# A change to a kernel

A Trainium2 kernel in raw Bass for eight cores. Each change is traced through the code before it is run; then its result is given, and at the end why.

## The inputs

From the reference program:

~~~python
D_MODEL = 1024
BATCH = 1
SEQ = 512
DEPTH = 2
N_MIXERS = 2
HEAD_DIM = 64
N_HEADS = D_MODEL // HEAD_DIM
DILATED_GROUPS = ((128, 1), (512, 4), (2048, 16))
N_GROUPS = len(DILATED_GROUPS)
ROPE_THETA = 500000.0
ROPE_DIM = HEAD_DIM // 4
BLK = 64
CONV_WIDTH = 3
FFN_HIDDEN = -(-8 * D_MODEL // (3 * 256)) * 256
NORM_EPS = 1e-6
NEG_INF = -1e30
kernel_name = "hybrid_dilated_attn_shortconv_adaln_encoder"
_drawn_inputs = setup_inputs
def setup_inputs(seed: int = 0) -> dict:
    key = jax.random.key(seed)
    ks = jax.random.split(key, 16)
    D, F = D_MODEL, FFN_HIDDEN
    n_a = (DEPTH + N_MIXERS - 1) // N_MIXERS
    n_b = DEPTH // N_MIXERS
    nrm = lambda k, shape, fan: jax.random.normal(k, shape, jnp.float32) * (fan ** -0.5)
    return {
        "x": jax.random.normal(ks[0], (BATCH, SEQ, D), jnp.float32),
        "c": jax.random.normal(ks[1], (BATCH, D), jnp.float32),
        "attn_w_qkv": nrm(ks[2], (n_a, D, N_GROUPS * 3 * D), D),
        "attn_w_o": nrm(ks[3], (n_a, D, D), D),
        "conv_w_in": nrm(ks[4], (n_b, D, 3 * D), D),
        "conv_w": nrm(ks[5], (n_b, CONV_WIDTH, D), CONV_WIDTH),
        "conv_w_out": nrm(ks[6], (n_b, D, D), D),
        "ada_w": nrm(ks[7], (DEPTH, D, 6 * D), D),
        "ada_b": 0.02 * jax.random.normal(ks[8], (DEPTH, 6 * D), jnp.float32),
        "norm_mix_g": 1.0 + 0.02 * jax.random.normal(ks[9], (DEPTH, D), jnp.float32),
        "norm_ffn_g": 1.0 + 0.02 * jax.random.normal(ks[10], (DEPTH, D), jnp.float32),
        "ffn_w_in": nrm(ks[11], (DEPTH, D, 2 * F), D),
        "ffn_w_out": nrm(ks[12], (DEPTH, F, D), F),
        "final_g": 1.0 + 0.02 * jax.random.normal(ks[13], (D,), jnp.float32),
    }
def setup_inputs(seed=0):
    import zlib
    import numpy as np
    out = dict(_drawn_inputs(seed))
    spreads = {}
    factors = {'norm_ffn_g': 2.885, 'norm_mix_g': 3.16, 'final_g': 2.779}
    for name, (base, spread) in spreads.items():
        noise = np.random.default_rng([zlib.crc32(name.encode()), seed]).standard_normal(out[name].shape)
        drawn = base * np.exp(spread * noise) if base else spread * noise
        out[name] = __import__('jax').numpy.asarray(drawn.astype(out[name].dtype))
    for name, factor in factors.items():
        out[name] = (out[name] * factor).astype(out[name].dtype)
    return out
~~~

## The kernel

This version passes the check below. Parts that the changes do not touch are left out, as marked.

~~~python
from contextlib import ExitStack
import numpy as np
import concourse.bass as bass
from concourse import mybir
F32 = mybir.dt.float32
F32R = mybir.dt.float32r
ALU = mybir.AluOpType
ACT = mybir.ActivationFunctionType
AXIS = mybir.AxisListType
P = 128
CORES = 8
D = 1024
S = 512
KT = D // P
F = 2816
FT = F // P
DH = 64
HEADS = D // DH
GROUPS = 3
EPS = 1e-6
SCALE = DH ** -0.5
NEG = -1e30
OWN = S // CORES
T = OWN + 2
REACH = 64
DILATION = (1, 4, 16)
GROUP_ORDER = (1, 2, 0)
CLASSES = 4
PER = S // CLASSES
ROWS = P // CLASSES
FROM, NQ = 16, 17
TQ = CLASSES * NQ
W0 = CLASSES * 49
CHUNK0 = W0 // 2
LEFT = CLASSES * FROM + 1
OWNED = slice(CLASSES * FROM, CLASSES * FROM + TQ)
KLEN = {1: S, 2: S, 0: W0}
KCOL = {1: 0, 2: S, 0: 2 * S}
KEYS = 2 * S + W0
SCOL = {1: 0, 2: PER, 0: 2 * PER}
SCORES = 2 * PER + W0
QUARTERS = 4
QF = D // QUARTERS
SLAB = KT * QF
HALF = D // 2
QHEADS = HEADS // QUARTERS
RING, RING_MORE = 6, 5
LATER_ORDER = (10, 0, 1, 6, 7, 8, 9, 2, 3, 4, 5)
HI1, HI2 = 3, 2
ARING = 6
HEAD_SLOTS = (2, 3, 4, 5)
JOBS = 12
FIRST_JOBS = 2
JOB_VEC = (1, 0, 2, 3, 4, 5, 7, 6, 8, 9, 10, 11)
QUARTER_SLABS = (("Q", 1), ("Q", 2), ("Q", 0), ("V", 0), ("K", 1), ("K", 0), ("K", 2))
VALUE_SLABS = (("V", 1), ("V", 2))
TILES = (("Q", 1, 0), ("Q", 2, 0), ("Q", 0, 0), ("QT", 0, 0), ("V", 0, 0),
         *(("K", g, pair) for g in (1, 0, 2) for pair in (0, 1)))
NT = len(TILES)
def qkv_stream():
    order = []
    for q in range(QUARTERS):
        order += [(what, g, q) for what, g in QUARTER_SLABS]
        if q:
            order += [(what, g, q - 1) for what, g in VALUE_SLABS]
    return order + [(what, g, QUARTERS - 1) for what, g in VALUE_SLABS]
STREAM = qkv_stream()
SLAB_OF = {slab: n for n, slab in enumerate(STREAM)}
QKV_SLABS = len(STREAM)
QKV_TILES = QUARTERS * NT
WO = QKV_SLABS
PAIRS = FT // 2
FFN_IN0 = WO + QUARTERS
FFN_OUT0 = FFN_IN0 + FT
CONV_IN = FFN_OUT0 + PAIRS
CONV_OUT = CONV_IN + 3 * QUARTERS
FFN_IN1 = CONV_OUT + QUARTERS
FFN_OUT1 = FFN_IN1 + FT
SLABS = FFN_OUT1 + PAIRS
SPLITS = [n for n in range(CONV_OUT) if n >= QKV_SLABS or STREAM[n][:2] not in VALUE_SLABS]
SPLIT_NO = {n: i for i, n in enumerate(SPLITS)}
QKV_SPLITS = QUARTERS * len(QUARTER_SLABS)
JOINED = CONV_OUT + len(LATER_ORDER)
FILLS = ([(WO + 2 * i, WO + 2 * i + 1) for i in range(2)] + [(n, n + 1) for n in range(FFN_IN0, FFN_OUT0, 2)]
# ... lines 85 to 87 left out
FILL_OF = {n: f for f, slabs in enumerate(FILLS) for n in slabs}
FILL_BANKS = 3
HT_BANK = (3, 6)
DOWN_BANK = 4
NORM_BANK = 6
SBANK, PTBANK, YBANK, OBANKS = 2, 4, 5, (7, 6)
XBANK = 4
SPREADS = ((1, 2), (3, 4))
SPREAD_BANKS = ((2, 3, 4, 5), (0, 1, 2, 3))
SH1, SC1, G1, SH2, SC2, G2 = (KT * n for n in range(6))
L1 = 6 * KT
GATES = (G1, G2, L1 + G1, L1 + G2, None)
SLOT_CHUNKS = (2, 2, 2, 1, 2, 2, 2, 2, 2, 2, 1)
CHUNKS = [divmod(c, KT) for c in range(JOBS * KT)]
CHUNK_SLOT = [slot for slot, n in enumerate(SLOT_CHUNKS * QUARTERS) for _ in range(n)]
CHUNK_LAG = 3
HEAD_CHUNKS = FIRST_JOBS * KT
assert len(CHUNK_SLOT) + HEAD_CHUNKS == len(CHUNKS)
def tile_slab(j):
    q, i = divmod(j, NT)
    what, g, _ = TILES[i]
    return SLAB_OF[what[0], g, q]
def first_tile(n):
    return min(j for j in range(QKV_TILES) if tile_slab(j) == n)
def last_tile(n):
    if n >= QKV_SLABS:
        return QKV_TILES + n - QKV_SLABS + 1
    return max(j for j in range(QKV_TILES) if tile_slab(j) == n and TILES[j % NT][0] != "QT") + 1
def buffers(slabs, slot_of):
    slot, before, uses, last, count = {}, {}, {}, {}, {}
    for i, n in enumerate(slabs):
        k = slot[n] = slot_of(i, n)
        before[n] = last.get(k)
        last[k] = n
        uses[n] = count[k] = count.get(k, 0) + 1
    return slot, before, uses
def raw_slot(i, n):
    if n < QKV_SLABS:
        return n % RING
    if n < JOINED:
        return LATER_ORDER[(n - QKV_SLABS) % len(LATER_ORDER)]
    turn = (JOINED - QKV_SLABS) % len(LATER_ORDER)
    spare = range(RING + RING_MORE, RING + RING_MORE + HI1 + HI2)
    longer = (*spare, *LATER_ORDER[turn:], *LATER_ORDER[:turn])
    return longer[(n - JOINED) % len(longer)]
def hi_slot(i, n):
    return i % HI1 if n < QKV_SLABS else (i - QKV_SPLITS) % (HI1 + HI2)
RAW_SLOT, RAW_BEFORE, RAW_USE = buffers(range(SLABS), raw_slot)
HI_SLOT, HI_BEFORE, _ = buffers(SPLITS, hi_slot)
def chunk_buffers():
    slots, before, uses, last, count = [], [], [], {}, {}
    for c in range(JOBS * KT):
        slot = c % (ARING + 2 * len(HEAD_SLOTS)) if c < HEAD_CHUNKS else (c - HEAD_CHUNKS) % ARING
        slots.append(slot)
        before.append(last.get(slot))
        last[slot] = c
        count[slot] = count.get(slot, 0) + 1
        uses.append(count[slot])
    return slots, before, uses
ADA_SLOT, ADA_BEFORE, ADA_USE = chunk_buffers()
def head_chunks(slot):
    own = [ARING + 2 * HEAD_SLOTS.index(slot) + i for i in range(2)]
    return max(c for c in range(HEAD_CHUNKS) if ADA_SLOT[c] in own) + 1
def attention_slots():
    at = {name: {} for name in "STYO"}
    for q in range(QUARTERS):
        base, last = (q + 1) * NT, q == QUARTERS - 1
        for i, slot in enumerate((0, 2)):
            at["S"].setdefault(base + slot, []).append(2 * q + i)
        for i, slot in enumerate((1, 2, 3, 4) if last else (1, 2, 4, 5)):
            at["T"].setdefault(base + slot, []).append(QHEADS * q + i)
        for i in range(2 * KT):
            at["Y"].setdefault(base + (5 if last else 6) + i // 4, []).append(2 * KT * q + i)
        at["O"].setdefault(base + (9 if last else NT), []).extend((2 * q, 2 * q + 1))
    return at
AT = attention_slots()
SLOTS = max(AT["O"]) + 1
def split_slots():
    highs, j = {}, 0
    for i, n in enumerate(SPLITS[2:QKV_SPLITS], 2):
        j = max(j, first_tile(SPLITS[i - 2]))
        if HI_BEFORE[n] is not None:
            j = max(j, last_tile(HI_BEFORE[n]))
        highs.setdefault(j, []).append(n)
    for i in range(HI1):
        highs.setdefault(QKV_TILES + 3 + 2 * i, []).append(WO + i)
    return highs
HIGHS_AT = split_slots()
SPREAD_SLOT = QKV_TILES
def encoder(nc, xT, xown, cb, wstream, adaw, adab, gains, convw, masks, rope, ident, edges, yout):
    with ExitStack() as ctx:
        at = [(nc.sbuf_base + 63) // 64 * 64]
        def sb(name, shape, dt=F32):
            t = nc.alloc_sbuf_tensor_at(name, shape, dt, offset=at[0])
            at[0] += (4 * int(np.prod(shape[1:])) + 63) // 64 * 64
            return t
        def sem(name):
            return ctx.enter_context(nc.semaphore(name))
# ... lines 186 to 195 left out
        K = sb("keys", [P, 2, KEYS])
        PT = sb("probs_t", [P, CLASSES, 2, QHEADS, NQ])
# ... lines 198 to 201 left out
        ada_at = at[0]
        aring = sb("ada_ring", [P, ARING, D])
        cond = sb("cond", [P, D])
        y_at = at[0]
# ... lines 206 to 215 left out
        a_in = sb("act_parts", [P, KT, 2 * T], F32R)
        modv = sb("mod", [P, JOBS * KT])
        bias = sb("ada_bias", [P, JOBS * KT])
        gain = sb("gains", [P, 5 * KT])
        aff = sb("mod_gain", [P, 4 * KT])
# ... lines 221 to 237 left out
        assert at[0] <= rot_end
        raw2, wlo2 = [], []
        for i, a in enumerate((h_at, h_at + 4 * SLAB, h_at + 8 * SLAB, h_at + 12 * SLAB, ada_at,
                               whi1_at, whi1_at + 4 * SLAB, whi1_at + 8 * SLAB, tok_at, tok_at + 4 * SLAB)):
            at[0] = a
            raw2.append(sb(f"w_raw_more{i}", [P, SLAB]))
            at[0] = a
            if i < RING_MORE:
                wlo2.append(sb(f"w_lo_more{i}", [P, SLAB], F32R))
        at[0] = k_at
        xall = sb("x_all", [P, KT, S])
        assert at[0] <= k_end
        at[0] = tok_at
        sqall = sb("squares_all", [P, KT, S])
        at[0] = y_at
        stdall = sb("rms_all", [P, 2, S])
        ones = sb("ones", [P, P])
        assert at[0] <= rope_at
        at[0] = tok_at
        whi2 = sb("w_hi_more", [P, HI2, SLAB], F32R)
        assert at[0] <= k_at
        at[0] = ada_at + 4 * SLAB
        gates1 = sb("gates_by_token", [T, 3, D])
        gates2 = sb("gates_by_token_2", [T, 2, D])
        assert at[0] <= y_at
        at[0] = y_at
        hid = sb("hidden_parts", [P, FT, 2 * T], F32R)
        hidtok = sb("hidden_by_token", [T, 2, QF])
        gate = sb("gate", [T, QF])
        both = sb("gate_up", [T, HALF])
        assert at[0] <= rope_at
        at[0] = y_at
        hid_full = sb("hidden", [P, FT, OWN])
        at[0] = rope_at
        x = sb("x_own", [T, D])
        xn = sb("x_normed", [T, D])
        assert at[0] <= rot_end
        at[0] = k_at
        gated = sb("gated", [T, D])
        low_rows = sb("low_rows", [T, D])
        hT = sb("h_transposed", [P, KT, T])
        y_in = sb("conv_y", [P, KT, OWN])
        btok = sb("conv_b", [T, QF])
        cuT = sb("conv_cu_t", [P, 2, T])
        z = sb("conv_z", [P, 2, OWN])
        ctok_at = at[0]
        ctok = sb("conv_c", [T, QF])
        cutok = sb("conv_cu", [T, QF])
        assert at[0] <= k_end
        at[0] = ctok_at
        gu_low = sb("gate_up_low", [T, HALF])
        ps = ctx.enter_context(nc.psum_tensor("ps", [P, 8, 512], F32))
        flat = ps[:, :, :].rearrange("p b n -> p (b n)")
        raw_in = [sem(f"raw_in{i}") for i in range(RING + RING_MORE + HI1 + HI2)]
        ada_in = [sem(f"ada_in{i}") for i in range(ARING + 2 * len(HEAD_SLOTS))]
        x_in = [sem(f"x_in{i}") for i in range(4)]
        xown_in = sem("xown_in")
        small_in = sem("small_in")
        ident_in = sem("ident_in")
        tables_in = sem("tables_in")
        cond_ready = sem("cond_ready")
        setup = sem("setup")
        zeroed = sem("zeroed")
        mod_ready = sem("mod_ready")
        sqall_ready = sem("sqall_ready")
        ssqall_ready = sem("ssqall_ready")
        stdall_ready = sem("stdall_ready")
        xnall_ready = sem("xnall_ready")
        gain_ready = sem("gain_ready")
        hall_ready = sem("hall_ready")
        xt_done = sem("xt_done")
        xt_ready = sem("xt_ready")
        hhi_ready = sem("hhi_ready")
        hlo_dve = sem("hlo_dve")
        hi_ready = sem("hi_ready")
        lo_ready = sem("lo_ready")
        tile_done = sem("tile_done")
        q_copied = sem("q_copied")
        qk_read = sem("qk_read")
        qk_ready = sem("qk_ready")
        v_ready = sem("v_ready")
        s_done = sem("s_done")
        s_read = sem("s_read")
        exp_done = sem("exp_done")
        prob_ready = sem("prob_ready")
        pt_done = sem("pt_done")
        pt_ready = sem("pt_ready")
        y_done = sem("y_done")
        y_ready = sem("y_ready")
        pv_done = sem("pv_done")
        o_hi = sem("o_hi")
        o_ready = sem("o_ready")
        spread_done = sem("spread_done")
        gb_ready = sem("gb_ready")
        link_dve = sem("link_dve")
        low_ready = sem("low_ready")
        gu_low_ready = sem("gu_low_ready")
        both_ready = sem("both_ready")
        gate_ready = sem("gate_ready")
        hidtok_ready = sem("hidtok_ready")
        ht_done = sem("ht_done")
        hid_hi = sem("hid_hi")
        hid_lo = sem("hid_lo")
        c_ready = sem("c_ready")
        cu_ready = sem("cu_ready")
        b_ready = sem("b_ready")
        cut_ready = sem("cut_ready")
        cu_turned = sem("cu_turned")
        b_turned = sem("b_turned")
        y_made = sem("y_made")
        x_read = sem("x_read")
# ... lines 349 to 355 left out
        h_hi = sem("h_hi_ready")
        h_ready = sem("h_ready")
        fin_ready = sem("fin_ready")
        out_done = sem("out_done")
        down_half = sem("down_half")
        tile_read = []
        for j in range(QKV_TILES):
            q, i = divmod(j, NT)
            what, g, _ = TILES[i]
            if what == "Q":
                tile_read.append((q_copied, GROUPS * q + i + 1))
            elif what == "V":
                tile_read.append((v_ready, q + 1))
            else:
                turned = sum(kind in ("QT", "K") for kind, _, _ in TILES[:i + 1])
                tile_read.append((qk_read, (1 + 2 * GROUPS) * q + turned))
        QK_QUARTER = 1 + 2 * GROUPS
        counts = {s_: 0 for s_ in ("x", "hid", "both", "cu", "b")}
        sems = {"x": x_read, "hid": hidtok_ready, "both": both_ready, "cu": cu_ready, "b": b_ready}
        fill_read = []
        for slabs in FILLS:
            n = slabs[0]
            if n < FFN_IN0 or CONV_OUT <= n < FFN_IN1:
                if n == CONV_OUT:
                    counts["x"] += 2
                what = "x"
            elif n < FFN_OUT0:
                what = "hid"
            elif n >= FFN_IN1:
                what = "both"
            else:
                what = "cu" if len(slabs) == 2 else "b"
            counts[what] += 1
            fill_read.append((sems[what], counts[what]))
        def hi(n, cols):
            i = HI_SLOT[n]
            return whi1[:, i, cols] if i < HI1 else whi2[:, i - HI1, cols]
        def lo(n, cols):
            i = RAW_SLOT[n]
            return wlo1[:, i, cols] if i < RING else wlo2[i - RING][:, cols]
        def raw(n, cols):
            i = RAW_SLOT[n]
            return raw1[:, i, cols] if i < RING else raw2[i - RING][:, cols]
        def ada(c):
            i = ADA_SLOT[c]
            if i < ARING:
                return aring[:, i, :]
            slot, a = divmod(i - ARING, 2)
            return raw1[:, HEAD_SLOTS[slot], a * D:a * D + D]
        def gate_rows(v, rows, cols):
            return gates1[rows, v, cols] if v < 3 else gates2[rows, v - 3, cols]
        def by_class(t):
            return t.rearrange("p (i r) -> p r i", r=CLASSES)
        def split(n):
            return n in SPLIT_NO
        def half(i):
            return slice(DH * i, DH * i + DH)
        def cols_of(i):
            return slice(HALF * i, HALF * i + HALF)
        ALL = slice(0, SLAB)
        WIDE, NARROW = slice(0, T), slice(0, OWN)
        block = ctx.enter_context(nc.Block())
        @block.sync
        def _(sp):
            def load_slab(n):
                slot = RAW_SLOT[n]
                before = RAW_BEFORE[n]
                if before is not None and (before >= QKV_SLABS or split(before)):
                    sp.wait_ge(tile_done, last_tile(before))
                elif before is not None:
                    sp.wait_ge(pv_done, QHEADS * (STREAM[before][2] + 1))
                elif slot in HEAD_SLOTS:
                    sp.wait_ge(mod_ready, head_chunks(slot))
                elif RING <= slot < RING + RING_MORE - 1:
                    sp.wait_ge(tile_done, QKV_TILES)
                elif slot == RING + RING_MORE - 1:
                    sp.wait_ge(mod_ready, JOBS * KT)
                elif slot >= RING + RING_MORE:
                    sp.wait_ge(tile_done, last_tile(CONV_OUT - 1))
                sp.dma_start(raw(n, ALL), wstream[n]).then_inc(raw_in[slot], 16)
            def load_chunk(c):
                if ADA_BEFORE[c] is not None:
                    sp.wait_ge(mod_ready, ADA_BEFORE[c] + 1)
                sp.dma_start(ada(c), adaw[CHUNKS[c]]).then_inc(ada_in[ADA_SLOT[c]], 16)
            sp.dma_start(cond[:, :], cb).then_inc(small_in, 16)
            sp.dma_start(bias[:, :], adab).then_inc(small_in, 16)
            sp.dma_start(gain[:, :], gains).then_inc(small_in, 16)
            sp.dma_start(idn[:, :], ident).then_inc(ident_in, 16)
            for i in range(4):
                sp.dma_start(xall[:, 2 * i:2 * i + 2, :], xT[:, 2 * i:2 * i + 2, :]).then_inc(x_in[i], 16)
            for c in range(HEAD_CHUNKS):
                load_chunk(c)
            load_slab(0)
            load_slab(1)
            for dst, src in ((cosT, rope[0]), (sinT, rope[1]), (mask, masks), (cw, convw), (edge, edges)):
                sp.dma_start(dst[:, :], src).then_inc(tables_in, 16)
            c = 0
            for n in range(2, SLABS):
                load_slab(n)
                while c < len(CHUNK_SLOT) and tile_slab(CHUNK_SLOT[c]) <= n - CHUNK_LAG:
                    load_chunk(HEAD_CHUNKS + c)
                    c += 1
                if n == WO + 2:
                    sp.wait_ge(qk_ready, QUARTERS * QK_QUARTER)
                    sp.dma_start(x[:, :], xown).then_inc(xown_in, 16)
            for i in range(2):
                sp.wait_ge(fin_ready, i + 1)
                sp.dma_start(yout[:, cols_of(i)], xn[NARROW, cols_of(i)]).then_inc(out_done, 16)
            sp.wait_ge(out_done, 32)
        @block.scalar
        def _(act):
            highs_done = [0]
            def highs(upto):
                for n in range(highs_done[0], min(upto + 1, CONV_OUT)):
                    highs_done[0] = n + 1
                    if not split(n):
                        continue
                    if HI_BEFORE[n] is not None:
                        act.wait_ge(tile_done, last_tile(HI_BEFORE[n]))
                    elif HI_SLOT[n] >= HI1:
                        act.wait_ge(y_done, 2 * KT * QUARTERS)
                    act.wait_ge(raw_in[RAW_SLOT[n]], 16 * RAW_USE[n])
                    nc.scalar.copy(hi(n, ALL), raw(n, ALL)).then_inc(hi_ready, 1)
            act.wait_ge(small_in, 48)
            nc.scalar.activation(cond[:, :], cond[:, :], ACT.Silu).then_inc(cond_ready, 1)
            for k in range(KT):
                act.wait_ge(x_in[k // 2], 16)
                nc.scalar.activation(sqall[:, k, :], xall[:, k, :], ACT.Square).then_inc(sqall_ready, 1)
            act.wait_ge(setup, 1)
            act.wait_ge(ssqall_ready, 1)
            nc.scalar.activation(stdall[:, 0, :], ps[:, NORM_BANK, :], ACT.Sqrt, bias=eps[:, 0:1],
                                 scale=1.0 / D).then_inc(stdall_ready, 1)
            act.wait_ge(gain_ready, 1)
            for k in range(KT):
                act.wait_ge(xnall_ready, k + 1)
                act.wait_ge(mod_ready, KT + k + 1)
                nc.scalar.activation(xall[:, k, :], xall[:, k, :], ACT.Identity, bias=modv[:, SH1 + k:SH1 + k + 1],
                                     scale=aff[:, k:k + 1]).then_inc(hall_ready, 1)
                act.wait_ge(hall_ready, k + 1)
                nc.scalar.copy(hh[:, k, :], xall[:, k, :]).then_inc(hhi_ready, 1)
            highs(1)
            def take_turned(k):
                act.wait_ge(xt_done, k + 1)
                nc.scalar.copy(htok[:, :, k * P:k * P + P],
                               ps[:, XBANK + k % 4, :].rearrange("p (r n) -> p r n", r=CLASSES)).then_inc(xt_ready, 1)
            def take_probs(hd):
                act.wait_ge(s_read, hd + 1)
                b = hd % 2
                nc.scalar.activation(probs[:, b, :], probs[:, b, :], ACT.Exp, bias=nmax[:, b:b + 1], scale=-1.0,
                                     accum_out=den[:, b:b + 1]).then_inc(exp_done, 1)
            def take_pt(hd):
                q, h = divmod(hd, QHEADS)
                act.wait_ge(pt_done, hd + 1)
                if h == 0 and q:
                    act.wait_ge(pv_done, QHEADS * q)
                far = ps[:, PTBANK, 0:2 * P].rearrange("p (g r n) -> p r g n", g=2, r=CLASSES)
                near = ps[0:CHUNK0, PTBANK, 2 * P:4 * P].rearrange("p (c r n) -> p c r n", c=2, r=CLASSES)
                nc.scalar.copy(PT[:, :, :, h, :], far[:, :, :, 0:NQ]).then_inc(pt_ready, 1)
                nc.scalar.copy(PT0[:, h, :, :].rearrange("p c (a r) -> p c r a", r=CLASSES),
                               near[:, :, :, 0:NQ]).then_inc(pt_ready, 1)
            def take_mixed(i):
                q, step = divmod(i, 2 * KT)
                act.wait_ge(y_done, i + 1)
                if step == 0 and q:
                    act.wait_ge(pv_done, QHEADS * q)
                k, rp = divmod(step, 2)
                n = 2 * QHEADS * NQ
                dst = mixed[:, k, :, :].rearrange("p m (a r) -> p r m a", r=CLASSES)[:, 2 * rp:2 * rp + 2, :, :]
                nc.scalar.copy(dst, ps[:, YBANK + i % 2, 0:2 * n].rearrange("p (r m a) -> p r m a", r=2, a=NQ)
                               ).then_inc(y_ready, 1)
            def take_o(pair):
                act.wait_ge(pv_done, 2 * pair + 2)
                bank = OBANKS[pair % 2]
                nc.scalar.copy(a_in[:, pair, 0:OWN], ps[:, bank, 1:1 + OWN]).then_inc(o_hi, 1)
                nc.scalar.copy(a_in[:, pair, OWN:T], ps[:, bank, 0:T:T - 1]).then_inc(o_hi, 1)
            def take_spread(v, i, bank):
                act.wait_ge(spread_done, 2 * v + i + 1)
                act.wait_ge(mod_ready, JOBS * KT)
                nc.scalar.copy(gate_rows(v, WIDE, cols_of(i)), ps[WIDE, bank, :]).then_inc(gb_ready, 1)
            for j in range(SLOTS):
# ... lines 536 to 570 left out
            def load_table(function):
                nc.scalar.activation(warm[:, warmed[0]:warmed[0] + 1], eps[0:1, 0:1], function)
                warmed[0] += 1
            def take_low(r, n, bank):
                if r == 6:
                    act.wait_ge(down_half, 2)
                else:
                    act.wait_ge(tile_done, last_tile(n))
                if r >= 6:
                    act.wait_ge(x_read, r - 1)
                nc.scalar.copy(low_rows[NARROW, cols_of(r % 2)], ps[OWN:2 * OWN, bank, :]).then_inc(low_ready, 1)
            def norm(i, rows, next_slab, table):
# ... lines 583 to 587 left out
                nc.scalar.activation(std[rows, :], ssq[rows, 2:3], ACT.Sqrt, bias=eps[rows, 0:1],
                                     scale=1.0 / D).then_inc(std_ready, 1)
                if next_slab is None:
                    return
                for a, bank in enumerate(SPREAD_BANKS[i] if i < len(SPREADS) else ()):
                    take_spread(SPREADS[i][a // 2], a % 2, bank)
                n = rows.stop
                for hf in range(2) if rows is WIDE else ():
                    act.wait_ge(h_made, 2 * i + hf + 1)
                    k = slice(4 * hf, 4 * hf + 4)
                    nc.scalar.copy(a_in[:, k, 0:n], hT[:, k, 0:n]).then_inc(h_hi, 1)
                if table is not None:
                    load_table(table)
                highs(next_slab + 2)
            def take_hidden(layer, i, n):
                c = layer * PAIRS + i
                act.wait_ge(ht_done, c + 1)
                src = ps[:, HT_BANK[c % 2], 0:2 * n].rearrange("p (a n) -> p a n", a=2)
                dst = hid_full if layer else hid
                nc.scalar.copy(dst[:, 2 * i:2 * i + 2, 0:n], src).then_inc(hid_hi, 1)
# ... lines 608 to 628 left out
                        act.wait_ge(hidtok_ready, c)
                    nc.scalar.activation(gate[rows, :], src, ACT.Silu).then_inc(gate_ready, 1)
                load_table(ACT.Sqrt)
                highs(n_out + 3)
                take_hidden(layer, PAIRS - 1, n)
                highs(n_out + PAIRS + 1)
            load_table(ACT.Sqrt)
            highs(WO + QUARTERS + 1)
            norm(0, WIDE, FFN_IN0, ACT.Silu)
            ffn(0, FFN_IN0, FFN_OUT0, WIDE)
            norm(1, WIDE, CONV_IN, None)
            def take_cu(i):
                act.wait_ge(cu_turned, i + 1)
                if i:
                    act.wait_ge(y_made, i)
                src = ps[:, HT_BANK[i % 2], 0:2 * T].rearrange("p (a n) -> p a n", a=2)
                nc.scalar.copy(cuT[:, :, 1:OWN + 1], src[:, :, 0:OWN]).then_inc(cut_ready, 1)
                nc.scalar.copy(cuT[:, :, 0:T:T - 1], src[:, :, OWN:T]).then_inc(cut_ready, 1)
            for i in range(QUARTERS):
                n = CONV_IN + 3 * i
                highs(n + 4)
                act.wait_ge(tile_done, last_tile(n + 1))
                if i:
                    act.wait_ge(cu_ready, i)
                nc.scalar.copy(ctok[:, :], ps[WIDE, FILL_OF[n] % FILL_BANKS, 0:QF]).then_inc(c_ready, 1)
                take_cu(i)
                highs(n + 5)
                act.wait_ge(tile_done, last_tile(n + 2))
                nc.scalar.copy(btok[NARROW, :], ps[NARROW, FILL_OF[n + 2] % FILL_BANKS, 0:QF]).then_inc(b_ready, 1)
            for i in range(2):
                n = CONV_OUT + 2 * i + 1
                highs(n + 2)
                take_low(4 + i, n, FILL_OF[n] % FILL_BANKS)
            norm(2, NARROW, FFN_IN1, ACT.Silu)
            ffn(1, FFN_IN1, FFN_OUT1, NARROW)
            for i in range(2):
                take_low(6 + i, SLABS - 1, DOWN_BANK + i)
            norm(3, NARROW, None, None)
        @block.vector
        def _(dve):
            links, lows_done = [0], [0]
            def link(ins):
                links[0] += 1
                ins.then_inc(link_dve, 1)
                dve.wait_ge(link_dve, links[0])
            def lows(upto):
                for n in range(lows_done[0], min(upto + 1, CONV_OUT)):
                    lows_done[0] = n + 1
                    if not split(n):
                        continue
                    dve.wait_ge(hi_ready, SPLIT_NO[n] + 1)
                    nc.vector.tensor_tensor(lo(n, ALL), raw(n, ALL), hi(n, ALL).bitcast(F32),
                                            ALU.subtract).then_inc(lo_ready, 1)
            def chunk(c):
                job, k = CHUNKS[c]
                dve.wait_ge(ada_in[ADA_SLOT[c]], 16 * ADA_USE[c])
                m = KT * JOB_VEC[job] + k
                nc.vector.tensor_tensor_reduce(ada(c), ada(c), cond[:, :], 1.0, bias[:, m:m + 1], ALU.mult, ALU.add,
                                               modv[:, m:m + 1]).then_inc(mod_ready, 1)
            def mod_gain(i, vec):
                g = slice(KT * i, KT * i + KT)
                dve.wait_ge(mod_ready, KT * JOB_VEC.index(vec // KT) + KT)
                nc.vector.scalar_tensor_tensor(out=aff[:, g], in0=modv[:, vec:vec + KT], scalar=1.0, in1=gain[:, g],
                                               op0=ALU.add, op1=ALU.mult).then_inc(gain_ready, 1)
                dve.wait_ge(gain_ready, i + 1)
            nc.vector.memset(eps[:, :], EPS)
            link(nc.vector.memset(ones[:, :], 1.0))
            nc.vector.memset(turn[:, :], 0.0).then_inc(setup, 1)
            nc.vector.memset(ps[:, SBANK:SBANK + 2, :], 0.0).then_inc(zeroed, 1)
            dve.wait_ge(cond_ready, 1)
            for c in range(HEAD_CHUNKS):
                chunk(c)
                if c == 4:
                    dve.wait_ge(stdall_ready, 1)
                    link(nc.vector.reciprocal(stdall[:, 1, :], stdall[:, 0, :]))
                if 5 <= c < 5 + KT:
                    xk = xall[:, c - 5, :]
                    nc.vector.tensor_tensor(xk, xk, stdall[:, 1, :], ALU.mult).then_inc(xnall_ready, 1)
                if c == KT:
                    mod_gain(0, SC1)
            for k in range(KT):
                dve.wait_ge(hhi_ready, k + 1)
                nc.vector.tensor_tensor(hl[:, k, :], xall[:, k, :], hh[:, k, :].bitcast(F32),
                                        ALU.subtract).then_inc(hlo_dve, 1)
            swap = [(r + 8) % 16 if r < 16 else r for r in range(32)]
            def rotate(j, count):
                what, g, part = TILES[j % NT]
                dve.wait_ge(tile_done, j + 1)
                n = KLEN[g] if what == "K" else 2 * GROUPS * TQ
                src, a, b = ps[:, j % 2, 0:n], ropeA[:, 0:n], ropeB[:, 0:n]
                cos, sin, a2, b2, src2 = cosT[:, 0:n], sinT[:, 0:n], a, b, src
                if what == "QT":
                    src2, a2, b2 = (t.rearrange("p (i n) -> p i n", n=TQ) for t in (src, a, b))
                    cos, sin = (t[:, OWNED].unsqueeze(1).broadcast_to([P, 2 * GROUPS, TQ]) for t in (cosT, sinT))
                    to, a3, b3 = queries[:, :, :], a2, b2
                elif g:
                    to = K[:, part, KCOL[g]:KCOL[g] + S].rearrange("p (r i) -> p r i", r=CLASSES)
                    a3, b3 = by_class(a), by_class(b)
                else:
                    to, a3, b3 = K[:, part, KCOL[g]:KCOL[g] + n], a, b
                link(nc.vector.tensor_tensor(a2, src2, cos, ALU.mult))
                nc.vector.stream_shuffle(b, src, swap).then_inc(qk_read, 1)
                dve.wait_ge(qk_read, count)
                link(nc.vector.tensor_tensor(b2, b2, sin, ALU.mult))
                nc.vector.tensor_tensor(to, a3, b3, ALU.add).then_inc(qk_ready, 1)
                dve.wait_ge(qk_ready, count)
            def masked(hd):
                b = hd % 2
                dve.wait_ge(s_done, hd // 2 + 1)
                if hd >= 2:
                    dve.wait_ge(pt_done, hd - 1)
                nc.vector.memset(turn[:, b:b + 1], 0.0)
                nc.vector.tensor_tensor_reduce(probs[:, b, :], ps[:, SBANK + b, 0:SCORES], mask[:, :], -SCALE, 3e38,
                                               ALU.add, ALU.min, nmax[:, b:b + 1]).then_inc(s_read, 1)
            def normalise(hd):
                b = hd % 2
                dve.wait_ge(exp_done, hd + 1)
                link(nc.vector.reciprocal(rden[:, b:b + 1], den[:, b:b + 1]))
                nc.vector.tensor_scalar(probs[:, b, :], probs[:, b, :], rden[:, b:b + 1], None,
                                        ALU.mult).then_inc(prob_ready, 1)
            def low_o(pair):
                dve.wait_ge(o_hi, 2 * pair + 2)
                bank = OBANKS[pair % 2]
                nc.vector.tensor_tensor(a_in[:, pair, T:T + OWN], ps[:, bank, 1:1 + OWN],
                                        a_in[:, pair, 0:OWN].bitcast(F32), ALU.subtract)
                nc.vector.tensor_tensor(a_in[:, pair, T + OWN:2 * T], ps[:, bank, 0:T:T - 1],
                                        a_in[:, pair, OWN:T].bitcast(F32), ALU.subtract).then_inc(o_ready, 1)
# ... lines 756 to 758 left out
            for j in range(SLOTS):
                chunks = [i for i, slot in enumerate(CHUNK_SLOT) if slot == j]
                for n in HIGHS_AT.get(j, ()) if j < QKV_TILES else ():
                    lows(n)
                for i in chunks[:1]:
                    chunk(HEAD_CHUNKS + i)
                for pair in AT["S"].get(j, ()):
                    masked(2 * pair)
                    masked(2 * pair + 1)
                for i in chunks[1:]:
                    chunk(HEAD_CHUNKS + i)
                for pair in AT["S"].get(j, ()):
                    normalise(2 * pair)
# ... lines 772 to 776 left out
                for n in HIGHS_AT.get(j, ()) if j >= QKV_TILES else ():
                    lows(n)
                if j < QKV_TILES and TILES[j % NT][0] in ("K", "QT"):
                    count += 1
                    rotate(j, count)
            def residual(r, n, banks, rows, v, halves):
                dve.wait_ge(gb_ready, 2 * v + 2)
                for i in halves:
                    if len(halves) == 2 and i == 0:
                        dve.wait_ge(down_half, v // 2 + 1)
                    else:
# ... lines 788 to 790 left out
                    g = gate_rows(v, rows, cols_of(i))
                    if rows is NARROW:
                        dve.wait_ge(low_ready, r + i - 3)
                        nc.vector.tensor_tensor(a, src, low_rows[rows, cols_of(i)], ALU.add).then_inc(x_read, 1)
# ... lines 795 to 801 left out
            def norm(i, rows, shift, next_slab):
# ... lines 803 to 806 left out
                link(nc.vector.reciprocal(rstd[rows, :], std[rows, :]))
                if shift is None:
                    for hf in range(2):
                        dve.wait_ge(gb_ready, 2 * len(GATES))
                        nc.vector.scalar_tensor_tensor(out=xn[rows, cols_of(hf)], in0=x[rows, cols_of(hf)],
                                                       scalar=rstd[rows, 0:1], in1=gate_rows(4, rows, cols_of(hf)),
                                                       op0=ALU.mult, op1=ALU.mult).then_inc(fin_ready, 1)
                    return
                for hf in range(2):
                    nc.vector.tensor_scalar(xn[rows, cols_of(hf)], x[rows, cols_of(hf)], rstd[rows, 0:1], None,
                                            ALU.mult).then_inc(xn_ready, 1)
                for hf in range(2):
                    dve.wait_ge(nt_done, 2 * i + hf + 1)
                    def by_tile(t, first):
                        return t[:, first + 4 * hf:first + 4 * hf + 4].unsqueeze(2).broadcast_to([P, 4, n])
# ... lines 822 to 824 left out
                    nc.vector.tensor_tensor(h4, h4, by_tile(modv, shift), ALU.add).then_inc(h_made, 1)
                for hf in range(2) if rows is WIDE else ():
                    k = slice(4 * hf, 4 * hf + 4)
                    dve.wait_ge(h_hi, 2 * i + hf + 1)
# ... lines 829 to 831 left out
            def low_hidden(layer, i, n):
                c = layer * PAIRS + i
                dve.wait_ge(hid_hi, c + 1)
                src = ps[:, HT_BANK[c % 2], 0:2 * n].rearrange("p (a n) -> p a n", a=2)
                nc.vector.tensor_tensor(hid[:, 2 * i:2 * i + 2, n:2 * n], src,
                                        hid[:, 2 * i:2 * i + 2, 0:n].bitcast(F32), ALU.subtract).then_inc(hid_lo, 1)
            def ffn(layer, n_in, n_out, rows):
                n = rows.stop
                for i in range(PAIRS):
# ... lines 841 to 850 left out
                    else:
                        u_src = ps[rows, bank, QF:2 * QF]
                    if i and not layer:
                        low_hidden(layer, i - 1, n)
                    lows(up + 3)
# ... lines 856 to 860 left out
                lows(n_out + 3)
                if not layer:
                    low_hidden(layer, PAIRS - 1, n)
                lows(n_out + PAIRS)
# ... lines 865 to 876 left out
            def convolve(i):
# ... lines 878 to 880 left out
                for w in range(3):
                    for a in (0, 1):
                        tap = cw[:, 3 * (2 * i + a) + w:3 * (2 * i + a) + w + 1]
                        src = cuT[:, a, w:w + OWN]
                        if w == 0:
                            ins = nc.vector.tensor_scalar(z[:, a, :], src, tap, None, ALU.mult)
                        else:
                            ins = nc.vector.scalar_tensor_tensor(out=z[:, a, :], in0=src, scalar=tap, in1=z[:, a, :],
# ... lines 889 to 911 left out
            residual(6, SLABS - 1, (DOWN_BANK, DOWN_BANK + 1), NARROW, 3, (0, 1))
            norm(3, NARROW, None, None)
        @block.tensor
        def _(pe):
            def weights(n):
                if split(n):
                    pe.wait_ge(lo_ready, SPLIT_NO[n] + 1)
                else:
                    pe.wait_ge(raw_in[RAW_SLOT[n]], 16 * RAW_USE[n])
            def turn_tokens(k):
                pe.wait_ge(hall_ready, k + 1)
                if k >= 4:
                    pe.wait_ge(xt_ready, k - 3)
                for r in range(CLASSES):
                    last = nc.tensor.transpose(ps[:, XBANK + k % 4, r * P:r * P + P], xall[:, k, r:S:CLASSES],
                                               idn[:, :])
                last.then_inc(xt_done, 1)
# ... lines 929 to 942 left out
            def transpose(hd):
                b = hd % 2
                pe.wait_ge(prob_ready, hd + 1)
                if hd:
                    pe.wait_ge(pt_ready, 2 * hd)
                for i in range(4):
                    n, col = (P, i * P) if i < 2 else (CHUNK0, 2 * P + (i - 2) * CHUNK0)
                    last = nc.tensor.transpose(ps[0:n, PTBANK, i * P:i * P + P], probs[:, b, col:col + n], idn[:, :])
                last.then_inc(pt_done, 1)
# ... lines 952 to 966 left out
            def values(pair):
# ... lines 968 to 974 left out
                for g in (1, 2):
                    n = SLAB_OF["V", g, q]
                    weights(n)
                    for k in range(KT):
                        for b, h in heads:
                            w = slice(k * QF + h * DH, k * QF + h * DH + DH)
                            nc.tensor.matmul(outs[b], raw(n, w), mixed[:, k, (g - 1) * QHEADS + h, 0:T],
                                             start=(g == 1 and k == 0), stop=False)
                for c in (0, 1):
                    for b, h in heads:
# ... lines 985 to 988 left out
            def three(out_, a_hi, a_lo, b_hi, b_lo, first, stop):
                nc.tensor.matmul(out_, a_hi, b_hi, start=first, stop=False)
                nc.tensor.matmul(out_, a_lo, b_hi, start=False, stop=False)
                return nc.tensor.matmul(out_, a_hi, b_lo, start=False, stop=stop)
            def tile(j):
                q, i = divmod(j, NT)
                what, g, part = TILES[i]
                n = tile_slab(j)
                bank = j % 2
                if j >= 2:
# ... lines 999 to 1028 left out
            def spread(v, hf, bank):
                vec = GATES[v]
                if vec is not None:
                    pe.wait_ge(mod_ready, KT * JOB_VEC.index(vec // KT) + KT)
                src = gain[:, 4 * KT:5 * KT] if vec is None else modv[:, vec:vec + KT]
                for m in range(4):
                    k = 4 * hf + m
                    last = nc.tensor.matmul(ps[WIDE, bank, m * P:m * P + P], src[:, k:k + 1].to_broadcast([P, T]),
                                            idn[:, :], start=True, stop=True)
                last.then_inc(spread_done, 1)
# ... lines 1039 to 1045 left out
            for j in range(SLOTS):
# ... lines 1047 to 1059 left out
                if j == SPREAD_SLOT:
                    for i in range(2):
                        pe.wait_ge(*tile_read[QKV_TILES - 1 - (QKV_TILES - 1 - i) % 2])
                        spread(0, i, i)
            def product(n, parts, rows, ready=None, per=1, between=None):
                f = FILL_OF[n]
                col = FILLS[f].index(n) * QF
                weights(n)
                if col == 0 and f >= FILL_BANKS:
                    pe.wait_ge(*fill_read[f - FILL_BANKS])
                m = rows.stop
                for k in range(KT):
                    if between is not None and k == KT // 2:
                        between()
                    if ready is not None and k % per == 0:
                        pe.wait_ge(ready[0], ready[1] + k // per + 1)
                    w = slice(k * QF, k * QF + QF)
                    if rows is NARROW:
                        last = nc.tensor.matmul(ps[half(k % 2), f % FILL_BANKS, col:col + QF], parts[:, k, 0:m],
                                                raw(n, w), start=(k < 2), stop=(k >= KT - 2))
# ... lines 1080 to 1083 left out
            def norm(i, rows):
                n = rows.stop
                for a, bank in enumerate(SPREAD_BANKS[i] if i < len(SPREADS) else ()):
                    if i and bank < FILL_BANKS:
                        pe.wait_ge(*fill_read[max(f for f in range(len(FILLS)) if FILLS[f][0] < CONV_IN
                                                  and f % FILL_BANKS == bank)])
                    spread(SPREADS[i][a // 2], a % 2, bank)
                for hf in range(2):
# ... lines 1092 to 1097 left out
            def turn_hidden(layer, i, rows):
                c, n = layer * PAIRS + i, rows.stop
                pe.wait_ge(hidtok_ready, c + 1)
                if c >= PAIRS + 2:
                    pe.wait_ge(hid_hi, c - 1)
                elif c >= 2:
                    pe.wait_ge(hid_lo, c - 1)
                for a in range(2):
                    last = nc.tensor.transpose(ps[:, HT_BANK[c % 2], a * n:a * n + n],
                                               hidtok[rows, i % 2, a * P:a * P + P], idn[rows, rows])
                last.then_inc(ht_done, 1)
            def ffn(layer, n_in, n_out, rows, normed):
                m = rows.stop
                for i in range(PAIRS):
                    parts, made = (hT, h_made) if layer else (a_in, h_ready)
                    product(n_in + 2 * i, parts, rows, (made, 2 * normed) if i == 0 else None, 4)
                    product(n_in + 2 * i + 1, parts, rows)
                    if i:
                        turn_hidden(layer, i - 1, rows)
                for s in range(PAIRS):
# ... lines 1118 to 1120 left out
                    for hf in range(2):
                        for a in range(2):
                            k = 2 * s + a
                            w = slice(a * D + hf * HALF, a * D + hf * HALF + HALF)
                            first, stop = k == 0, k == FT - 1
                            if rows is NARROW:
                                last = nc.tensor.matmul(ps[half(a), DOWN_BANK + hf, :], hid_full[:, k, 0:m], raw(n, w),
                                                        start=(s == 0), stop=(s == PAIRS - 1))
                            else:
                                last = three(ps[rows, DOWN_BANK + hf, :], hid[:, k, 0:m], hid[:, k, m:2 * m],
                                             hi(n, w), lo(n, w), first, stop)
                            if stop and hf == 0:
                                last.then_inc(down_half, 1)
                    last.then_inc(tile_done, 1)
                    if s == 1:
                        turn_hidden(layer, PAIRS - 1, rows)
            def turn_cu(i):
                pe.wait_ge(cu_ready, i + 1)
                if i >= 2:
                    pe.wait_ge(y_made, i - 1)
                for a in range(2):
                    last = nc.tensor.transpose(ps[:, HT_BANK[i % 2], a * T:a * T + T], cutok[:, a * P:a * P + P],
                                               idn[WIDE, WIDE])
                last.then_inc(cu_turned, 1)
            def turn_b(i):
                pe.wait_ge(b_ready, i + 1)
                pe.wait_ge(cut_ready, 2 * i + 2)
                for a in range(2):
                    c = 2 * T + a * OWN
                    last = nc.tensor.transpose(ps[:, HT_BANK[i % 2], c:c + OWN], btok[NARROW, a * P:a * P + P],
                                               idn[NARROW, NARROW])
                last.then_inc(b_turned, 1)
# ... lines 1153 to 1155 left out
            norm(0, WIDE)
            pe.wait_ge(gb_ready, 2 + 2 * len(SPREADS[0]))
            ffn(0, FFN_IN0, FFN_OUT0, WIDE, 0)
            norm(1, WIDE)
            pe.wait_ge(gb_ready, 2 * len(GATES))
            for i in range(QUARTERS):
                n = CONV_IN + 3 * i
                product(n, a_in, WIDE, (h_ready, 2) if i == 0 else None, 4)
                if i:
                    turn_b(i - 1)
# ... lines 1166 to 1172 left out
def core_tokens(core):
    return (OWN * core - LEFT + np.arange(S)) % S
def core_constants(core):
# ... lines 1176 to 1178 left out
    for r in range(CLASSES):
        for a in range(NQ):
            if not 0 <= CLASSES * (FROM + a) + r - (LEFT - 1) < T:
                continue
            qt, row = by_class[r, FROM + a], masks[r, a]
            for g in range(GROUPS):
                kt = by_class[r] if g else tok[:W0]
                seen = ((qt - kt) % DILATION[g] == 0) & (np.abs(qt - kt) <= REACH * DILATION[g])
                row[SCOL[g]:SCOL[g] + len(kt)] = np.where(seen, 0, NEG)
    half = DH // 8
    inv = np.float32(500000.0) ** (-np.arange(half, dtype=np.float32) * np.float32(2.0 / (DH // 4)))
    ang = (tok.astype(np.float32)[None, :] * inv[:, None]).astype(np.float32)
    rope = np.zeros((2, P, S), np.float32)
    rope[0] = 1
# ... lines 1193 to 1200 left out
def column_slabs(w):
    n = w.shape[1] // QF
    return w.reshape(KT, P, n, QF).transpose(2, 1, 0, 3).reshape(n, P, SLAB)
# ... lines 1204 to 1209 left out
    def ffn(w_in, w_out):
        g, u = column_slabs(w_in[:, :F]), column_slabs(w_in[:, F:])
        out.append(np.stack([g, u], axis=1).reshape(FT, P, SLAB))
        out.append(w_out.reshape(PAIRS, 2, P, D).transpose(0, 2, 1, 3).reshape(PAIRS, P, SLAB))
# ... lines 1214 to 1221 left out
def feature_major(v):
    return np.ascontiguousarray(v.reshape(-1, P).T)
def kernel(x, c, attn_w_qkv, attn_w_o, conv_w_in, conv_w, conv_w_out, ada_w, ada_b, norm_mix_g, norm_ffn_g,
           ffn_w_in, ffn_w_out, final_g):
    import concourse.bacc as bacc
    from concourse.bass_utils import run_bass_kernel_spmd
    a = {k: np.asarray(v) for k, v in locals().items() if k not in ("bacc", "run_bass_kernel_spmd")}
    gains = np.concatenate([feature_major(g) for g in (a["norm_mix_g"][0], a["norm_ffn_g"][0], a["norm_mix_g"][1],
                                                       a["norm_ffn_g"][1], a["final_g"])], axis=1)
    vecs = a["ada_w"].reshape(2, D, 6, KT, P).transpose(0, 2, 3, 4, 1).reshape(JOBS, KT, P, D)
    shared = {
        "cb": np.broadcast_to(a["c"][0], (P, D)),
        "wstream": weight_stream(a["attn_w_qkv"][0], a["attn_w_o"][0], a["ffn_w_in"], a["ffn_w_out"],
                                 a["conv_w_in"][0], a["conv_w_out"][0]),
        "adaw": vecs[list(JOB_VEC)],
        "adab": feature_major(a["ada_b"]),
        "gains": gains,
# ... lines 1239 to 1243 left out
    for core in range(CORES):
# ... lines 1245 to 1250 left out
    args = [nc.dram_tensor(k, v.shape, mybir.dt.from_np(v.dtype), kind="ExternalInput").ap()
            for k, v in maps[0].items()]
    args.append(nc.dram_tensor("y", (OWN, D), F32, kind="ExternalOutput").ap())
    encoder(nc, *args)
    r = run_bass_kernel_spmd(nc, maps, core_ids=list(range(CORES)))
    return np.concatenate([r.results[i]["y"] for i in range(CORES)])[None]
~~~

## The check

Each version is built for the chip and then run in the instruction-level simulator with its race detector on. The run must end, and the outputs must be finite and agree with the reference within bounds. A version can fail by a data race, a semaphore race, a deadlock, NaN or inf, wrong values, a read of memory that it has not written, or a refusal by the build. The simulator fills memory that was never written with NaN and refuses most reads of bytes that still belong to an earlier tile. The race detector takes semaphore waits and drains, with what follows from them, as order. Queue order serves between TensorE's matmuls and transposes, except in the row-tile case below; on another engine it does not order a compute instruction's write after an earlier compute instruction's read, whatever the distance. It also counts as data races, when nothing orders them, two engines on one PSUM bank and 32-partition quadrant, reads included; two matmuls from different row tiles of one tiling mode into one bank and quadrant; and two Pool instructions in which different Q7 cores both read or both write the same 16 partitions, the cores being counted from each operand's start partition. A wait on an engine's compute instruction covers its earlier compute instructions. Most reads of SBUF or PSUM bytes last written under another tensor's name are refused, padding included.

## Change 1, to the kernel above

~~~diff
--- before.py
+++ after.py
@@ -434,8 +434,6 @@
                     sp.wait_ge(tile_done, last_tile(CONV_OUT - 1))
                 sp.dma_start(raw(n, ALL), wstream[n]).then_inc(raw_in[slot], 16)
             def load_chunk(c):
-                if ADA_BEFORE[c] is not None:
-                    sp.wait_ge(mod_ready, ADA_BEFORE[c] + 1)
                 sp.dma_start(ada(c), adaw[CHUNKS[c]]).then_inc(ada_in[ADA_SLOT[c]], 16)
             sp.dma_start(cond[:, :], cb).then_inc(small_in, 16)
             sp.dma_start(bias[:, :], adab).then_inc(small_in, 16)
@@ -449,12 +447,8 @@
             load_slab(1)
             for dst, src in ((cosT, rope[0]), (sinT, rope[1]), (mask, masks), (cw, convw), (edge, edges)):
                 sp.dma_start(dst[:, :], src).then_inc(tables_in, 16)
-            c = 0
             for n in range(2, SLABS):
                 load_slab(n)
-                while c < len(CHUNK_SLOT) and tile_slab(CHUNK_SLOT[c]) <= n - CHUNK_LAG:
-                    load_chunk(HEAD_CHUNKS + c)
-                    c += 1
                 if n == WO + 2:
                     sp.wait_ge(qk_ready, QUARTERS * QK_QUARTER)
                     sp.dma_start(x[:, :], xown).then_inc(xown_in, 16)
@@ -462,6 +456,13 @@
                 sp.wait_ge(fin_ready, i + 1)
                 sp.dma_start(yout[:, cols_of(i)], xn[NARROW, cols_of(i)]).then_inc(out_done, 16)
             sp.wait_ge(out_done, 32)
+        @block.gpsimd
+        def _(pool):
+            pool.wait_ge(raw_in[RAW_SLOT[1]], 16 * RAW_USE[1])
+            for c in range(HEAD_CHUNKS, JOBS * KT):
+                if ADA_BEFORE[c] is not None:
+                    pool.wait_ge(mod_ready, ADA_BEFORE[c] + 1)
+                pool.dma_start(ada(c), adaw[CHUNKS[c]]).then_inc(ada_in[ADA_SLOT[c]], 16)
         @block.scalar
         def _(act):
             highs_done = [0]
~~~

### Trace

1. The diff, in order.
 - Hunk 1: `load_chunk` loses its `mod_ready` wait. It still writes `ada(c)` and increments `ada_in[ADA_SLOT[c]]`.
 - Hunk 2: the SP slab loop loses the counter `c` and the `load_chunk(HEAD_CHUNKS + c)` calls.
 - Hunk 3: a new Pool program waits on `raw_in[RAW_SLOT[1]]`, then loads chunks 16 to 95 with its own `mod_ready` waits. It touches `aring`, `mod_ready` and `ada_in[0..5]`.

2. Slot tables. `JOBS * KT` = 96 and `HEAD_CHUNKS` = 2·8 = 16. For c < 16 the slot is c % (6 + 2·4) = c % 14, so chunks 0 to 13 take slots 0 to 13, chunk 14 takes slot 0 and chunk 15 takes slot 1. From c = 16 the slot is (c − 16) % 6. Hence `ADA_BEFORE[14]` = 0, `ADA_BEFORE[15]` = 1, `ADA_BEFORE[16]` = 14, `ADA_BEFORE[17]` = 15, `ADA_BEFORE[18]` = 2 and `ADA_BEFORE[95]` = 89 (slot 79 % 6 = 1).

3. Hunk 1. Which calls of `load_chunk` remain? `for c in range(HEAD_CHUNKS): load_chunk(c)` stays on SP, with c = 0..15. For c = 0..13 `ADA_BEFORE` is None, so the removed wait never applied. For c = 14 it was `mod_ready` >= 1 and for c = 15 it was `mod_ready` >= 2. Does anything else hold these two back? SP before them issues `cond`, `bias`, `gain`, `idn`, four `xall` loads and chunks 0..13, none with a wait. SP's first waits come later, in `load_slab(2)` (slot 2 is in `HEAD_SLOTS`). Nothing holds chunk 14.

4. Consequence for bytes. Chunk 0 and chunk 14 both write `aring[:, 0, :]`, 4096 B per partition. DVE's `chunk(0)` waits for `cond_ready` and `ada_in[0]` >= 16, then reads and rewrites `ada(0)` in `tensor_tensor_reduce(ada(c), ada(c), ...)`, incrementing `mod_ready` to 1. No wait on `mod_ready` precedes DMA 14, so its write is unordered with that read and write. It is also unordered with DMA 0's write: the Trainium skill's page "DMA: Bandwidth & Descriptors" states that two DMAs on one queue or engine are not ordered in their writes, and that only the full completion semaphore orders them. Chunks 1 and 15 repeat this in slot 1. This is a data race on every schedule.

5. Consequence for the semaphore. `ada_in[0]` now takes 16 from chunk 0 and 16 from chunk 14, both possibly in flight, while DVE waits for 16. The same page warns that such a count can be filled by the later DMA's early engines. So a semaphore race is present too. Which is met first? Each DMA's data write comes before its completion increment, so the overlapping write to `aring` slot 0 stands ahead of the second increment.

6. Hunk 2. Do SP's other loads depend on the removed `mod_ready` waits? Slots 2..5 wait `head_chunks(slot)`: slot 2 owns 6 and 7, giving 8; slot 5 owns 12 and 13, giving 14. Slot 10, placed at `ada_at`, waits `mod_ready` >= 96 itself. The other reused slots wait on `tile_done` or `pv_done`. `take_spread` waits `mod_ready` >= 96 before writing `gates1` over the ring. These close by their own lines.

7. Hunk 3, gate. `RAW_SLOT[1]` = 1 and `RAW_USE[1]` = 1, so Pool waits `raw_in[1]` >= 16. The next user of slot 1 is slab 7, loaded only after `tile_done` reaches `last_tile(1)`, which needs slab 1 landed. The first increment alone meets the wait. No fault.

8. Hunk 3, trips. c = 16 waits `mod_ready` >= 15, after DVE has finished chunk 14. c = 18 waits >= 3, already passed by order. c = 50: slot 34 % 6 = 4, previous 44, wait >= 45. c = 95 waits >= 90. DVE's waits `16 * ADA_USE[c]` count uses in the same order, and chunk c − 6 is consumed before chunk c is issued. Does Pool deadlock? Each wait names an earlier chunk, and DVE consumes in order, so no cycle appears. The operand is a plain HBM to SBUF copy in F32, legal from Pool; the skill describes those as SWDGE DMAs. Pool touches no PSUM.

9. Weighing. The Pool part carries its reuse wait, but the two head chunks 14 and 15 left on SP have lost theirs. The certain fault is the unordered overwrite of `aring` slots 0 and 1 against DMAs 0 and 1 and DVE's first two chunks. The shared `ada_in[0]` and `ada_in[1]` counts are a second fault, reached with the later increments. Wrong modulation values would come only behind those. The forecast is a data race in the ada ring, with a semaphore race as the nearest alternative.

Verdict before the run: it fails with a data race (chance of passing: 3 in 100).

### Result

The version failed with a data race.

~~~text
RaceCondition: Single-core race (core 0)
WRITE(ada_ring_59) without proper synchronization with prior op WRITE(ada_ring_59) that updates ada_in0 to 16, but this WRITE only waited on ada_in0 >= 0. Both are SDMA packets (numbered per (queue, engine) ring, over the whole run, in the order their producers registered them): prior is packets on HWDGE queue of SP (qSPDynamicHW) engines 0,1,2,3,4,5,6,7,8,9,10,11,12,13,14,15 (#8 on engine 0); current is packets on HWDGE queue of SP (qSPDynamicHW) engines 0,1,2,3,4,5,6,7,8,9,10,11,12,13,14,15 (#22 on engine 0): same ring (engine 0), but no packet from #8 up to (not including) #22 carries DMB o [cut]
Prior Instruction I-137 :  SP DMACopy out=[dt.float32@ada_ring_59_set:[[6144, 128], [1, 1024]]] in=[dt.float32@adaw_set:[[1024, 128], [1, 1024]]] queue=qSPDynamicHW mode=Copy oob_is_err=True cce_op=AluOpType.bypass single_packet=False ant_dge_precooked=True  update:S[ada_in0]+=16
Current Instruction I-151 :  SP DMACopy out=[dt.float32@ada_ring_59_set:[[6144, 128], [1, 1024]]] in=[dt.float32@adaw_set+1835008:[[1024, 128], [1, 1024]]] queue=qSPDynamicHW mode=Copy oob_is_err=True cce_op=AluOpType.bypass single_packet=False ant_dge_precooked=True  update:S[ada_in0]+=16
~~~

## Trying a fix

Steps 3 and 4 found this: I-137 is chunk 0 and I-151 chunk 14 (1835008 = 14·128·1024), both writing ring slot 0 from SP. `load_chunk` must supply the missing `mod_ready` wait, for chunk 15 too. The new Pool loop already waits.

~~~diff
--- before.py
+++ after.py
@@ -435,4 +435,6 @@
                 sp.dma_start(raw(n, ALL), wstream[n]).then_inc(raw_in[slot], 16)
             def load_chunk(c):
+                if ADA_BEFORE[c] is not None:
+                    sp.wait_ge(mod_ready, ADA_BEFORE[c] + 1)
                 sp.dma_start(ada(c), adaw[CHUNKS[c]]).then_inc(ada_in[ADA_SLOT[c]], 16)
             sp.dma_start(cond[:, :], cb).then_inc(small_in, 16)
~~~

SP now issues chunk 14 after `mod_ready` >= 1 and chunk 15 after >= 2, so DVE has received and used chunks 0 and 1; the shared counts on `ada_in[0]` and `ada_in[1]` are ordered as well. Chunks 16 to 95 stay on Pool with their waits. The remaining risk is a fault hidden so far in the Pool loads, such as a rule against both DMA paths incrementing one semaphore. The printed waits leave no race visible. Chance of passing: 88 in 100.

The patched version stopped with an error in the simulator.

~~~text
RuntimeError: Attempt to update semaphore #116 ada_in0 in software dma but it must start at 0 and instead its value is 32
~~~

### A second try, on top of the first

The first fault is gone; another that it hid now shows. The message says that a software DMA updates `ada_in0`, which must start at 0 but holds 32. That 32 is the two SP loads of slot 0, chunks 0 and 14, 16 each. Chunk 16, the first load of the Pool loop, waits for `mod_ready` >= 15 and then increments the same semaphore. The line set off by the change is `then_inc(ada_in[ADA_SLOT[c]], 16)` in that loop. The same slip stands in slots 1 to 5, at 32 or 16. A repair can give the Pool loads semaphores that no SP load touches, and make DVE's `chunk` wait on them with counts from 1. Six, one per ring slot, keep a single load in flight per semaphore; `ada_in` stays for chunks 0 to 15.

~~~diff
--- before.py
+++ after.py
@@ -291,4 +291,5 @@
         raw_in = [sem(f"raw_in{i}") for i in range(RING + RING_MORE + HI1 + HI2)]
         ada_in = [sem(f"ada_in{i}") for i in range(ARING + 2 * len(HEAD_SLOTS))]
+        ada_pool = [sem(f"ada_pool{i}") for i in range(ARING)]
         x_in = [sem(f"x_in{i}") for i in range(4)]
         xown_in = sem("xown_in")
@@ -465,5 +466,5 @@
                 if ADA_BEFORE[c] is not None:
                     pool.wait_ge(mod_ready, ADA_BEFORE[c] + 1)
-                pool.dma_start(ada(c), adaw[CHUNKS[c]]).then_inc(ada_in[ADA_SLOT[c]], 16)
+                pool.dma_start(ada(c), adaw[CHUNKS[c]]).then_inc(ada_pool[ADA_SLOT[c]], 16)
         @block.scalar
         def _(act):
@@ -685,5 +686,8 @@
             def chunk(c):
                 job, k = CHUNKS[c]
-                dve.wait_ge(ada_in[ADA_SLOT[c]], 16 * ADA_USE[c])
+                if c < HEAD_CHUNKS:
+                    dve.wait_ge(ada_in[ADA_SLOT[c]], 16 * ADA_USE[c])
+                else:
+                    dve.wait_ge(ada_pool[ADA_SLOT[c]], 16 * ((c - HEAD_CHUNKS) // ARING + 1))
                 m = KT * JOB_VEC[job] + k
                 nc.vector.tensor_tensor_reduce(ada(c), ada(c), cond[:, :], 1.0, bias[:, m:m + 1], ALU.mult, ALU.add,
~~~

Each new semaphore starts at 0 and is incremented by Pool alone. Chunk 16 brings `ada_pool[0]` to 16 and chunk 22 to 32, and DVE waits for those counts; chunk 95 is the fourteenth use of slot 1, at 224. The `mod_ready` waits still order reuse of bytes and of counts. The risks are six more semaphores against the limit, where the printed ones leave room, and a further rule on software DMAs. Chance of passing: 89 in 100.

The patched version passed the check.

The runs confirm both parts: with the wait restored the race report is gone, and with `ada_pool` the check passes; the patched version was not run on a chip. The patch cures both faults, and chunks 16 to 95 stay on Pool. It gives up a part of the change: SP still stops for `mod_ready` before chunks 14 and 15, and so before slabs 0 and 1.

## Why change 1 failed

The deciding rule is in the Trainium skill's page "DMA: Bandwidth & Descriptors": two DMAs on one queue are not ordered in their writes; the completed semaphore orders them. Before the change the `mod_ready` wait carried that order, because `chunk(0)` and `chunk(1)` had themselves waited for their loads. A chip would be harmed too: chunk 14 may land before or during the DVE's use of chunk 0, or under chunk 0's own write, and then the modulation vector is wrong.

The second fault has its rule on the same page: a DMA's semaphore is dedicated and must be 0 at its first DMA use. The simulator holds software DMAs, those issued from Pool, to this. The kernel before the change met no such refusal, since all its ring loads came from SP.

The trace in hindsight. Step 3 decided the first fault: of the chunks that stay on SP, the deleted wait applied to 14 and 15 only. Step 4 named the unordered DMA pair on slot 0. The slots, the `mod_ready` thresholds of steps 2, 3 and 8, and the `head_chunks` values 8 and 14 hold on a recount.

Step 5's second fault, two increments of `ada_in[0]` in flight, is real by the skill page but was not reported. The patched version does not have it, since the restored wait holds chunk 14 until chunk 0 is consumed.

Step 8 checked the Pool loads for counts, reuse, deadlock and legality, but not for what their semaphores already held when the first one was issued. The second fault lay there, and step 9 does not weigh it; the first try's forecast named the shared semaphore as a risk. In step 7, that `tile_done` needs slab 1 landed rests on the partly left-out `tile`.

To carry over. When some DMAs of a ring move to another queue together with their reuse wait, list which loads stay on the old queue and check whether any of them reuses a slot. Here 16 head chunks over 14 slots left two that did. Then check the semaphores: a load that moves to Pool needs one that is still 0 at its first software DMA.
